# A change to a kernel

A Trainium2 kernel in Tile. Each change is traced through the code before it is run; then its result is given, and at the end why.

## The inputs

From the reference program:

~~~python
D_MODEL = 1024
BATCH = 1
SEQ = 1024
DEPTH = 1
N_HEADS = 8
N_KV_HEADS = 2
HEAD_DIM = 64
ATTN_WIDTH = N_HEADS * HEAD_DIM
KV_WIDTH = N_KV_HEADS * HEAD_DIM
WINDOW = 128
ATTN_BLOCK = 128
CONV_CH = 512
CONV_WIDTH = 31
Q_END = ATTN_WIDTH
K_END = Q_END + KV_WIDTH
V_END = K_END + KV_WIDTH
CONV_END = V_END + 2 * CONV_CH
IN_WIDTH = CONV_END + 2 * D_MODEL
N_EXPERTS = 32
TOP_K = 4
D_EXPERT = D_MODEL
SWIGLU_ALPHA = 1.702
SWIGLU_LIMIT = 7.0
MOE_BLOCK = 128
LN_EPS = 1e-5
DEEPNORM_ALPHA = (2 * DEPTH) ** 0.25
DEEPNORM_BETA = (8 * DEPTH) ** -0.25
kernel_name = "hybrid_swa_sink_conformer_moe_deepnorm"
_drawn_inputs = setup_inputs
def setup_inputs(seed: int = 0) -> dict:
    key = jax.random.key(seed)
    ks = jax.random.split(key, 24)
    def nrm(k, shape, scale):
        return jax.random.normal(k, shape, jnp.float32) * scale
    x = nrm(ks[0], (BATCH, SEQ, D_MODEL), 1.0)
    col_scale = jnp.ones((IN_WIDTH,), jnp.float32).at[K_END:V_END].set(DEEPNORM_BETA)
    w_in = nrm(ks[1], (DEPTH, D_MODEL, IN_WIDTH), D_MODEL ** -0.5) * col_scale
    b_in = nrm(ks[2], (DEPTH, IN_WIDTH), 0.02)
    attn_sinks = nrm(ks[3], (DEPTH, N_HEADS), 0.5)
    w_attn_br = nrm(ks[4], (DEPTH, ATTN_WIDTH, D_MODEL), ATTN_WIDTH ** -0.5 * DEEPNORM_BETA)
    conv_w = nrm(ks[5], (DEPTH, CONV_WIDTH, CONV_CH), CONV_WIDTH ** -0.5)
    conv_b = nrm(ks[6], (DEPTH, CONV_CH), 0.02)
    conv_ln_g = 1.0 + nrm(ks[7], (DEPTH, CONV_CH), 0.02)
    conv_ln_b = nrm(ks[8], (DEPTH, CONV_CH), 0.02)
    w_conv_br = nrm(ks[9], (DEPTH, CONV_CH, D_MODEL), CONV_CH ** -0.5 * DEEPNORM_BETA)
    b_conv_br = nrm(ks[10], (DEPTH, D_MODEL), 0.02)
    w_o = nrm(ks[11], (DEPTH, D_MODEL, D_MODEL), D_MODEL ** -0.5 * DEEPNORM_BETA)
    ln1_g = 1.0 + nrm(ks[12], (DEPTH, D_MODEL), 0.02)
    ln1_b = nrm(ks[13], (DEPTH, D_MODEL), 0.02)
    w_router = nrm(ks[14], (DEPTH, D_MODEL, N_EXPERTS), D_MODEL ** -0.5)
    b_router = nrm(ks[15], (DEPTH, N_EXPERTS), 0.01)
    w_up = nrm(ks[16], (DEPTH, N_EXPERTS, D_MODEL, 2 * D_EXPERT), D_MODEL ** -0.5)
    b_up = nrm(ks[17], (DEPTH, N_EXPERTS, 2 * D_EXPERT), 0.02)
    w_down = nrm(ks[18], (DEPTH, N_EXPERTS, D_EXPERT, D_MODEL), D_EXPERT ** -0.5 * DEEPNORM_BETA)
    b_down = nrm(ks[19], (DEPTH, N_EXPERTS, D_MODEL), 0.02)
    ln2_g = 1.0 + nrm(ks[20], (DEPTH, D_MODEL), 0.02)
    ln2_b = nrm(ks[21], (DEPTH, D_MODEL), 0.02)
    return {"x": x, "w_in": w_in, "b_in": b_in, "attn_sinks": attn_sinks, "w_attn_br": w_attn_br,
            "conv_w": conv_w, "conv_b": conv_b, "conv_ln_g": conv_ln_g, "conv_ln_b": conv_ln_b,
            "w_conv_br": w_conv_br, "b_conv_br": b_conv_br, "w_o": w_o, "ln1_g": ln1_g, "ln1_b": ln1_b,
            "w_router": w_router, "b_router": b_router, "w_up": w_up, "b_up": b_up,
            "w_down": w_down, "b_down": b_down, "ln2_g": ln2_g, "ln2_b": ln2_b}
def setup_inputs(seed=0):
    import zlib
    import numpy as np
    out = dict(_drawn_inputs(seed))
    spreads = {}
    factors = {'b_in': 5.049,
     'attn_sinks': 8.0,
     'conv_b': 5.464,
     'conv_ln_g': 7.29,
     'conv_ln_b': 8.0,
     'b_conv_br': 3.73,
     'b_router': 4.316,
     'b_up': 8.0,
     'b_down': 6.532,
     'ln2_g': 2.951,
     'ln2_b': 2.749}
    for name, (base, spread) in spreads.items():
        noise = np.random.default_rng([zlib.crc32(name.encode()), seed]).standard_normal(out[name].shape)
        drawn = base * np.exp(spread * noise) if base else spread * noise
        out[name] = jnp.asarray(drawn.astype(out[name].dtype))
    for name, factor in factors.items():
        out[name] = (out[name] * factor).astype(out[name].dtype)
    return out
~~~

## The kernel

This version passes the check below. Parts that the changes do not touch are left out, as marked.

~~~python
import math
from contextlib import ExitStack
import concourse.bass as bass
import concourse.tile as tile
from concourse import mybir
from concourse.masks import make_identity
from concourse._compat import with_exitstack
F32 = mybir.dt.float32
F32R = mybir.dt.float32r
BF16 = mybir.dt.bfloat16
I32 = mybir.dt.int32
U32 = mybir.dt.uint32
# ... lines 13 to 17 left out
P = 128
S = 1024
D = 1024
NB = 8
KC = 8
NE = 32
TOPK = 4
# ... lines 25 to 30 left out
LIM = 7.0
SWA = 1.702
SIGC = float(1.0 / (1.0 + math.exp(-SWA * LIM)))
NPX = 64
NSL = 24
COLS = 6
LNK = 0
SPL = (1, 0)
FIRST = 3
NORD = 7
MID = 16
T_AT, RT, LOG, SEL = (18, 22), 2, 6, 9
TQ = 9
TA, TB, TC, TD, TE = 0, 2, 3, 7, 2
# ... lines 45 to 54 stand in the diff
                              conv_w, conv_b, conv_ln_g, conv_ln_b, w_conv_br, b_conv_br, w_o, ln1_g,
                              ln1_b, w_router, b_router, w_up, b_up, w_down, b_down, ln2_g, ln2_b, out):
    nc = tc.nc
    x, w_in, b_in = x[0], w_in[0], b_in
    w_attn_br, w_conv_br, w_o = w_attn_br[0], w_conv_br[0], w_o[0]
    conv_w, w_router = conv_w[0], w_router[0]
    w_up, b_up, w_down, b_down = w_up[0], b_up[0], w_down[0], b_down[0]
    out = out[0]
    const = ctx.enter_context(tc.tile_pool(name="const", bufs=1))
    dram = ctx.enter_context(tc.tile_pool(name="dram", bufs=1, space=DRAM))
    ident = const.tile([P, P], F32, name="ident")
    make_identity(nc, ident)
    eps_t = const.tile([P, 1], F32, name="eps_t")
    nc.vector.memset(eps_t, EPS)
    hd = dram.tile([S + P, D], F32, name="hd")
    yd = dram.tile([S + P, D], F32, name="yd")
    bud = {w: dram.tile([NE, 2 * D], F32, name=f"bud{w}") for w in (P, 32)}
    xti = dram.tile([P, 2], I32, name="xti")
    tab = dram.tile([NE * TR, 2], F32, name="tab")
    def split(hi, lo, src):
        nc.scalar.activation(hi, src, AF.Copy)
        nc.vector.tensor_tensor(lo, src, hi.bitcast(F32), op=ALU.subtract)
    def mm3(o, ah, al, bh, bl, start, stop):
        nc.tensor.matmul(o, ah, bh, start=start, stop=False)
        nc.tensor.matmul(o, ah, bl, start=False, stop=False)
        nc.tensor.matmul(o, al, bh, start=False, stop=stop)
    def acc(name):
        return ps.tile([P, 512], F32, name=name, tag="acc", bufs=5)
# ... lines 83 to 101 stand in the diff
            self.aT = {}
            self.ys = {}
            self.brow = {}
        def t(self, tag, name, shape, dt=F32, bufs=2):
            return mo.tile(list(shape), dt, name=f"{self.pfx}{name}", tag=tag, bufs=bufs)
        def fetch(self, row=None):
# ... lines 108 to 120 stand in the diff
            w = self.blocks[i][0]
            xg = self.xg[i] = self.t("xg", f"xg{i}", [P, D], bufs=XG)
            nc.gpsimd.indirect_dma_start(out=xg[:w, :], out_offset=None, in_=hd[:, :],
# ... lines 124 to 134 stand in the diff
                    nc.tensor.transpose(t[:, k * w:(k + 1) * w], self.xg[i][:w, (k0 + k) * P:(k0 + k + 1) * P],
                                        ident[:w, :w])
                tv = t[:, :n * w].rearrange("p (k t) -> p k t", k=n)
                if len(self.x[i]) == 2:
                    split(self.x[i][0][:, k0:k0 + n, :], self.x[i][1][:, k0:k0 + n, :], tv)
                else:
                    nc.scalar.activation(self.x[i][0][:, k0:k0 + n, :], tv, AF.Copy)
        def load(self, s):
            ev = self.ev()
            self.raw[s], self.held[s] = [], []
            for h in range(2):
                raw = self.wslot(s, f"w{s}{h}")
                if s < 8:
                    v, k = s // 4, 2 * (s % 4) + h
                    src = w_up[bass.ds(ev, 1), k * P:(k + 1) * P, v * S:(v + 1) * S]
                else:
                    src = w_down[bass.ds(ev, 1), (s - 8) * 256:(s - 7) * 256, :].rearrange(
                        "e (p j) n -> p (e j) n", j=2)[:, h, :]
                nc.sync.dma_start(raw, src)
                self.raw[s].append(raw)
        def wslot(self, s, name, dt=F32):
            early = [j for j in wfree if (j in wraw) == (name[0] == "w")]
            i = early[0] if early else wfree[0]
            wfree.remove(i)
            wraw.discard(i)
            self.held[s].append(i)
            return mo.tile([P, D], dt, name=f"{self.pfx}{name}", tag=f"W{i}", bufs=1)
        def split_w(self, s, h):
            if self.split:
                hi = self.wslot(s, f"h{s}{h}", F32R)
                lo = self.wslot(s, f"l{s}{h}", F32R)
                split(hi, lo, self.raw[s][h])
                if not self.keep:
                    wraw.add(self.held[s][0])
                    wfree.append(self.held[s].pop(0))
# ... lines 170 to 181 stand in the diff
                        "e (g n) -> e g n", g=ng)
                    for g in range(ng):
                        nc.gpsimd.dma_start(bg[g * w:(g + 1) * w], src[:, g].to_broadcast([w, 8 * w]))
        def bias_of(self, u):
            if u in self.brow:
# ... lines 187 to 215 stand in the diff
                            for g in range(ng):
                                if s < 8 and w == 32:
                                    rhs = b.rearrange("p (a f b t) -> p a b f t", a=2, b=2, t=2)[:, g // 2, g % 2]
                                else:
                                    rhs = b[:, g * 8 * w:(g + 1) * 8 * w]
                                nc.tensor.matmul(self.acc[i][0][g * w:(g + 1) * w, :8 * w], a[:, k, :], rhs,
# ... lines 222 to 280 stand in the diff
        wctx = ExitStack()
        wp = wctx.enter_context(tc.tile_pool(name="wp", bufs=2))
        ps = dctx.enter_context(tc.tile_pool(name="ps", bufs=1, space=PSUM))
        dctx.enter_context(tc.manual_schedule())
        def slot(tag, name, dt=F32, shape=(P, S)):
            return dn.tile(list(shape), dt, name=name, tag=tag)
        def mmps(name):
            return ps.tile([P, 512], F32, name=name, tag="mm", bufs=3)
        def tmp(name, shape=(P, S)):
            return wp.tile(list(shape), F32, name=name, tag="tmp", bufs=4)
        XH = [slot(f"X{k}", f"xh{k}", F32R) for k in range(KC)]
        XL = [slot(f"X{8 + k}", f"xl{k}", F32R) for k in range(KC)]
        halves = [slice(0, 512), slice(512, 1024)]
        class Unit:
            def __init__(self, name, srcs, nk, y, post):
                self.name, self.srcs, self.nk, self.y, self.post_of = name, srcs, nk, y, post
            def load(self):
                self.raw = wp.tile([P, self.nk, P], F32, name="wraw" + self.name, tag="wraw", bufs=2)
                for dst, src in self.srcs:
                    nc.sync.dma_start(self.raw[dst], src)
            def split(self):
                self.wh = wp.tile([P, self.nk, P], F32R, name="wh" + self.name, tag="wh")
                self.wl = wp.tile([P, self.nk, P], F32R, name="wl" + self.name, tag="wl")
                split(self.wh, self.wl, self.raw)
# ... lines 305 to 315 left out
        def in_cols(*cols):
            n = P // len(cols)
            return [((slice(None), slice(None), slice(i * n, (i + 1) * n)),
                     w_in[:, c0:c0 + n].rearrange("(k p) n -> p k n", p=P)) for i, c0 in enumerate(cols)]
        U = []
        xin = []
        def load_x(b):
            t = slot(f"O{b}", f"xin{b}")
            nc.sync.dma_start(t, x[b * P:(b + 1) * P, :])
            xin.append(t)
        QM = dn.tile([P, KC, S], F32, name="qkv", tag="QM")
# ... lines 327 to 341 left out
        def post_q(c):
            def post(h, sl, t):
                nc.scalar.activation(Q[c][:, sl], t, AF.Identity, bias=bq[:, c:c + 1])
            return post
        def post_k(h, sl, t):
            nc.scalar.activation(KT[:, sl], t, AF.Identity, bias=bin_c(4))
        vf = []
        def post_v(h, sl, t):
            if h == 0:
                vf.append(tmp("v"))
            nc.scalar.activation(vf[0][:, sl], t, AF.Identity, bias=bin_c(5))
        A, SG = [], {}
        def post_ug(c):
            def post(h, sl, t):
                if h == 0:
                    SG[c] = tmp(f"sg{c}")
                nc.scalar.activation(SG[c][:, sl], t, AF.Sigmoid, bias=bin_c(10 + c))
# ... lines 359 to 364 left out
        GT, M, GB = {}, [], {}
        def post_ga(c):
            def post(h, sl, t):
                if h == 0:
                    GT[c] = tmp(f"gt{c}")
                nc.scalar.activation(GT[c][:, sl], t, AF.Sigmoid, bias=bin_c(14 + c))
            return post
        def post_ya(c):
            def post(h, sl, t):
                if not M:
                    M.append(dn.tile([P, KC, S], F32, name="merged", tag="QM"))
                nc.vector.tensor_tensor(M[0][:, c, sl], t, GT[c][:, sl], op=ALU.mult)
            return post
        def post_gb(c):
            def post(h, sl, t):
                if h == 0:
                    GB[c] = slot(f"O{c}", f"gb{c}")
                nc.scalar.activation(GB[c][:, sl], t, AF.Sigmoid, bias=bin_c(22 + c))
# ... lines 383 to 390 left out
        cols = lambda c: slice(c * P, (c + 1) * P)
        U.append(Unit("uk", in_cols(Q_END), KC, X, post_k))
        U.append(Unit("uvv", in_cols(K_END), KC, X, post_v))
        for c in range(4):
            U.append(Unit(f"ug{c}", in_cols(V_END + 512 + c * P), KC, X, post_ug(c)))
            U.append(Unit(f"uv{c}", in_cols(V_END + c * P), KC, X, post_uv(c)))
            if c == 0:
                for q in range(4):
                    U.append(Unit(f"uq{q}", in_cols(q * 64, (q + 4) * 64), KC, X, post_q(q)))
        ga = [Unit(f"ga{c}", in_cols(C_END + c * P), KC, X, post_ga(c)) for c in range(KC)]
        for c in range(KC):
            ya = Unit(f"ya{c}", [(slice(g * 64, (g + 1) * 64), w_attn_br[g * 256:(g + 1) * 256, cols(c)]
# ... lines 403 to 405 left out
        for c in range(KC):
            U.append(Unit(f"gb{c}", in_cols(C_END + D + c * P), KC, X, post_gb(c)))
        for c in range(KC):
            U.append(Unit(f"yb{c}", [(slice(None), w_conv_br[:, cols(c)].rearrange("(c p) n -> p c n", p=P))], 4,
                          lambda: (ZH, ZL), post_yb(c)))
        def ahead(i):
            if i + 2 < len(U):
                U[i + 2].load()
            if i + 1 < len(U):
                U[i + 1].split()
# ... lines 416 to 438 left out
        for c in range(4):
            a = slot(f"A{c}", f"a{c}", shape=(P, PAD + S))
            nc.gpsimd.memset(a[:, :PAD], 0.0)
            A.append(a)
# ... lines 443 to 450 left out
        for t in (hd, yd):
# ... lines 452 to 460 left out
        nc.vector.tensor_copy(swap[:, 0:64], ident[:, 64:128])
        nc.vector.tensor_copy(swap[:, 64:128], ident[:, 0:64])
        def columns():
            t = ps.tile([P, 512], F32, name="pcol_ps", tag="o", bufs=1)
            nc.tensor.transpose(t[:, :50], prow, ident[:50, :50])
            nc.vector.tensor_copy(pcol, t[:, :50])
            t = ps.tile([P, 512], F32, name="cw_ps", tag="pt", bufs=2)
            for c in range(4):
                nc.tensor.transpose(t[:, c * CW:(c + 1) * CW], cwr[:, c * P:(c + 1) * P], ident[:CW, :CW])
# ... lines 470 to 478 left out
        for q in range(2):
            qs = slice(q * 256, (q + 1) * 256)
            ts = [ps.tile([P, 2, 256], F32, name=f"xT0{q}{j}", tag=tag, bufs=n)
                  for j, (tag, n) in enumerate(banks[4 * q:4 * q + 4])]
            for i in range(2):
                for k in range(KC):
                    nc.tensor.transpose(ts[k // 2][:, k % 2, i * P:(i + 1) * P], xin[2 * q + i][:, k * P:(k + 1) * P],
                                        ident)
            for j in range(4):
                for k in (2 * j, 2 * j + 1):
                    nc.scalar.activation(XH[k][:, qs], ts[j][:, k % 2, :], AF.Copy)
# ... lines 490 to 492 left out
                if q == SPL[0] and j == SPL[1]:
                    U[0].split()
        U[0].mm(0, {COLS: columns})
        for k in range(KC):
            t = ps.tile([P, 512], F32, name=f"xT1{k}", tag=("s", "pt")[k % 2], bufs=2)
            for i in range(4):
                nc.tensor.transpose(t[:, i * P:(i + 1) * P], xin[4 + i][:, k * P:(k + 1) * P], ident)
            split(XH[k][:, halves[1]], XL[k][:, halves[1]], t)
# ... lines 501 to 507 left out
        def conv_taps():
            for c in range(4):
                C.append(slot(f"C{c}", f"c{c}"))
# ... lines 511 to 530 left out
        def keys(b):
            k0 = max(b - 1, 0) * P
            return k0, (b + 1) * P - k0
        def scores(b, cs=(0, 2)):
            k0, W = keys(b)
# ... lines 536 to 542 left out
            for c0 in cs:
                t = [ps.tile([P, 2, 256], F32, name=f"s{b}{c0}{g}", tag="s", bufs=2) for g in range(2)]
                for c in range(2):
                    for g in range(2):
                        gs = slice(g * 64, (g + 1) * 64)
                        nc.tensor.matmul(t[g][:, c, :W], Q[c0 + c][gs, b * P:(b + 1) * P], KT[gs, k0:k0 + W],
# ... lines 549 to 553 left out
        def softmax(b):
            k0, W = keys(b)
            mx, nm, es, dsum = [wp.tile([P, 8], F32, name=f"{n}{b}", tag=n) for n in ("mx", "nm", "es", "dsum")]
            for j in range(2):
                nc.vector.tensor_reduce(mx[:, 4 * j:4 * j + 4], SC[b][j][:, :, :W], axis=AX.X, op=ALU.max)
# ... lines 559 to 563 left out
            for j in range(8):
                nc.scalar.activation(sc[j][:, :W], sc[j][:, :W], AF.Exp, bias=nm[:, j:j + 1],
                                     accum_out=dsum[:, j:j + 1])
            DS[b] = es, dsum
        def normalise(b):
            k0, W = keys(b)
# ... lines 570 to 574 left out
        class Values:
            def __init__(self, b):
                self.b = b
                self.k0, W = keys(b)
                self.nk = W // P
                self.ot = ps.tile([P, 512], F32, name=f"o{b}", tag="o", bufs=1)
                self.js = [(kc, g) for kc in range(self.nk) for g in range(2)]
            def pT(self, j):
                if j < len(self.js):
                    kc, g = self.js[j]
                    pt = ps.tile([P, 512], F32, name=f"pt{self.b}{kc}{g}", tag="pt", bufs=2)
                    for c in range(4):
                        nc.tensor.transpose(pt[:, c * P:(c + 1) * P], SC[self.b][2 * c + g][:, kc * P:(kc + 1) * P],
                                            ident)
                    nc.scalar.activation(PT[j], pt, AF.Copy)
            def pv(self, j):
                for kc, g in self.js[j:j + 2]:
                    nc.tensor.matmul(self.ot[g * 64:(g + 1) * 64, :], VT[:, self.k0 // P + kc, g * 64:(g + 1) * 64],
                                     PT[j + g], start=kc == 0, stop=kc == self.nk - 1)
            def hooks(self):
                steps = (lambda: self.pT(0), lambda: self.pT(1), lambda: self.pT(2),
                         lambda: (self.pT(3), self.pv(0)), lambda: self.pv(2))
                return dict(zip(V_AT, steps))
            def split(self):
                for c in range(4):
                    nc.scalar.activation(OH[c][:, cols(self.b)], self.ot[:, cols(c)], AF.Copy)
# ... lines 601 to 606 left out
        for h in range(2):
            t = ps.tile([P, 512], F32, name=f"vT{h}", tag="pt", bufs=2)
            for i in range(4):
                nc.tensor.transpose(t[:, i * P:(i + 1) * P], vf[0][:, (4 * h + i) * P:(4 * h + i + 1) * P], ident)
            nc.scalar.activation(VT[:, 4 * h:4 * h + 4, :], t.rearrange("p (b d) -> p b d", b=4), AF.Copy)
        for b in range(NB + 1):
# ... lines 613 to 620 left out
            U[i].mm(1, dict(zip(S_AT, (lambda: scores(b + 1, (0,)), lambda: scores(b + 1, (2,)))))
# ... lines 622 to 625 left out
            if b:
                v.split()
# ... lines 628 to 632 left out
        wide = {}
        def ln_sums():
            taps(4 * CW)
            sm = wide["s"] = tmp("csum")
# ... lines 637 to 640 left out
        def parts(n):
            wide[n, "h"], wide[n, "l"] = slot("O6", f"{n}h", F32R), slot("O7", f"{n}l", F32R)
            src = wide[n] if n == "s" else wide["q", 0]
            split(wide[n, "h"], wide[n, "l"], src)
        def ln_total(n, key, name):
            for h, sl in enumerate(halves):
                t = ps.tile([P, 512], F32, name=f"{name}{h}", tag="s", bufs=2)
                nc.tensor.matmul(t, onesr, wide[n, "h"][:, sl], start=True, stop=False)
                nc.tensor.matmul(t, onesr, wide[n, "l"][:, sl], start=False, stop=True)
                wide[key, h] = t
        def ln_center():
            for h, sl in enumerate(halves):
                for c in range(4):
                    nc.vector.tensor_tensor(C[c][:, sl], C[c][:, sl], wide["m", h], op=ALU.subtract)
        def ln_squares():
            for c in range(4):
                sq = wide["q", c] = tmp(f"sq{c}")
                nc.scalar.activation(sq, C[c], AF.Square)
        def ln_sumsq():
            sm = wide["q", 0]
            for c in range(1, 4):
                nc.vector.tensor_tensor(sm, sm, wide["q", c], op=ALU.add)
            parts("v")
        def ln_rstd():
            rs = wide["r"] = tmp("rs")
            for h, sl in enumerate(halves):
                nc.scalar.activation(rs[:, sl], wide["v", h], AF.Sqrt, bias=eps_t)
# ... lines 668 to 670 left out
        def swish(c):
            g_, b_ = pcol[:, 34 + c:35 + c], pcol[:, 38 + c:39 + c]
            sg = tmp(f"zs{c}")
            nc.scalar.activation(sg, C[c], AF.Sigmoid, bias=b_, scale=g_)
            z = tmp(f"z{c}")
            nc.vector.tensor_scalar(z, C[c], g_, b_, op0=ALU.mult, op1=ALU.add)
            nc.vector.tensor_tensor(z, z, sg, op=ALU.mult)
            zh, zl = slot(f"A{c}", f"zh{c}", F32R), slot(f"C{c}", f"zl{c}", F32R)
            split(zh, zl, z)
            ZH.append(zh)
            ZL.append(zl)
# ... lines 682 to 688 left out
        def load_wo(k):
            wraws[k] = wp.tile([P, D], F32, name=f"wo{k}", tag="tmp", bufs=4)
# ... lines 691 to 695 left out
        def split_wo(k):
            wh, wl = slot(f"X{k}", f"woh{k}", F32R), slot(f"X{8 + k}", f"wol{k}", F32R)
            split(wh, wl, wraws.pop(k))
            WH.append(wh)
            WL.append(wl)
# ... lines 701 to 711 left out
        for c in range(KC):
            i = 38 + c
            ahead(i)
            if c + 2 < KC:
# ... lines 716 to 725 left out
        M = M[0]
        wctx.close()
        wp = dctx.enter_context(tc.tile_pool(name="wp2", bufs=2, reuse_waits="tile"))
        rt = ctx.enter_context(tc.tile_pool(name="rt", bufs=1, side="right", reuse_waits="tile"))
        LG = []
        for i, ap in enumerate((ln1_g, ln1_b)):
            row = slot(f"C{i}", f"lrow{i}", shape=(1, D))
# ... lines 733 to 735 left out
            LG.append(bc)
# ... lines 737 to 744 left out
        for g in range(4):
            nc.gpsimd.memset(g32[g * 32:(g + 1) * 32], float(g))
            nc.gpsimd.memset(g64[g * 32:(g + 1) * 32], float(g // 2))
        before = rt.tile([P, P], BF16, name="before")
        nc.gpsimd.memset(before, 1.0)
        nc.gpsimd.affine_select(before, before, pattern=[[1, P]], compare_op=ALU.is_gt, fill=0.0, base=0,
                                channel_multiplier=-1)
        onesb = rt.tile([P, P], BF16, name="onesb")
        nc.gpsimd.memset(onesb, 1.0)
        IDX = (rt.tile([P, NE, 4, 2], F32, name="slt"), rt.tile([P, NE, 4], I32, name="gi"),
               rt.tile([P, NE, 4], I32, name="si"))
        REC = wp.tile([P, NB, TOPK, 2], F32, name="rec", tag="rec", bufs=1)
        for b in range(NB):
            nc.gpsimd.tensor_scalar(REC[:, b, :, 0], prt.to_broadcast([P, TOPK]), float(b * P), None, op0=ALU.add)
        ids = rt.tile([1, NE], I32, name="ids")
# ... lines 760 to 768 stand in the diff
            nc.gpsimd.tensor_tensor(id4, id4, ident[:, g * NE:(g + 1) * NE], op=ALU.add)
        ida = wp.tile([P, P], F32, name="ida", tag="ida", bufs=1)
        nc.gpsimd.tensor_scalar(ida, ident, ALPHA, None, op0=ALU.mult)
        wr = slot("C2", "wr", shape=(P, KC, NE))
        nc.sync.dma_start(wr, w_router.rearrange("(k p) e -> p k e", p=P))
        brow = wp.tile([1, NE], F32, name="brow0", tag="brow0", bufs=1)
        nc.sync.dma_start(brow, b_router)
        brt = slot("A2", "brt", shape=(P, NE))
        nc.gpsimd.partition_broadcast(brt, brow)
        bdr, bd = slot("O4", "bdr"), slot("O7", "bd", F32R)
        for g in range(3):
            nc.sync.dma_start(bdr[g * NE:(g + 1) * NE, :], b_down)
        MSK = slot("A3", "MSK", BF16, (P, NB, NE))
        CM = wp.tile([P, NB + 1, NE], BF16, name="CM", tag="CM", bufs=1)
        RGT = slot("C3", "RGT", F32R, (P, NB, P))
        MS, ST, RG, WO, YB, DST = {}, {}, {}, {}, {}, {}
        def wo_split(b):
            MS[b] = tuple(wp.tile([P, KC, P], F32R, name=f"m{a}{b}", tag=f"w{a}") for a in "hl")
            split(MS[b][0], MS[b][1], M[:, :, b * P:(b + 1) * P])
        def wo_mm(b, h, mid={}):
# ... lines 789 to 791 left out
            for ml, W in ((MS[b][0], WH), (MS[b][0], WL), (MS[b][1], WH)):
                for k in range(KC):
                    nc.tensor.matmul(t, ml[:, k, :], W[k][:, sl], start=n == 0, stop=n == 3 * KC - 1)
# ... lines 795 to 804 left out
        def ln1(b, mid=None):
# ... lines 806 to 809 left out
            nc.scalar.activation(rstd, mv[:, 1:2], AF.Sqrt, bias=eps_t)
# ... lines 811 to 820 left out
        def route_T(b, is_=range(2)):
            if 0 in is_:
                HT[b] = slot(f"O{2 + b % 2}", f"hT{b}", shape=(P, KC, P))
            hT = HT[b]
            for i in is_:
                t = ps.tile([P, 512], F32, name=f"hTp{b}{i}", tag="s", bufs=2)
                for k in range(4):
                    nc.tensor.transpose(t[:, k * P:(k + 1) * P], HB[b][:, (4 * i + k) * P:(4 * i + k + 1) * P], ident)
                nc.scalar.activation(hT[:, 4 * i:4 * i + 4, :], t.rearrange("p (k t) -> p k t", k=4), AF.Copy)
        def route(b):
            hT = HT.pop(b)
            t = ps.tile([P, 512], F32, name=f"lgp{b}", tag="o", bufs=1)
            for k in range(KC):
                g = slice(k % 4 * NE, (k % 4 + 1) * NE)
# ... lines 835 to 838 left out
        def select(b):
# ... lines 840 to 844 left out
            ng, ex, es = sm(b, "ng", [1]), sm(b, "ex", [TOPK]), sm(b, "esum", [1])
            nc.vector.max(top, lgt)
            nc.vector.tensor_scalar(ng, top[:, 0:1], -1.0, None, op0=ALU.mult)
            nc.scalar.activation(ex, top[:, :TOPK], AF.Exp, bias=ng, accum_out=es)
# ... lines 849 to 853 left out
            nc.vector.tensor_reduce(mk, e4.rearrange("p k e -> p e k"), axis=AX.X, op=ALU.add)
# ... lines 855 to 860 left out
        def rank(b):
# ... lines 862 to 868 left out
            e4r, rk, dst = sm(b, "e4r", [TOPK, NE]), sm(b, "rk", [TOPK]), sm(b, "dst", [TOPK], I32)
            nc.vector.tensor_tensor(e4r, e4, t[:, None, :NE].to_broadcast([P, TOPK, NE]), op=ALU.mult)
            nc.vector.tensor_reduce(rk, e4r, axis=AX.X, op=ALU.add)
            nc.vector.scalar_tensor_tensor(dst, tif, float(TR), rk, op0=ALU.mult, op1=ALU.add)
            RG[b], DST[b] = e4, dst
        def place(b):
            for k in range(TOPK):
                nc.gpsimd.indirect_dma_start(out=tab[:, :], out_offset=bass.IndirectOffsetOnAxis(
                    ap=DST[b][:, k:k + 1], axis=0), in_=REC[:, b, k, :], in_offset=None)
        def weigh(b):
# ... lines 879 to 882 left out
            nc.vector.tensor_reduce(gt, e4g.rearrange("p k e -> p e k"), axis=AX.X, op=ALU.add)
            eng = nc.gpsimd if b < NB - 2 else nc.vector
            eng.tensor_copy(rg[:, 0:2, :], gt[:, None, :].to_broadcast([P, 2, NE]))
            eng.tensor_tensor(rg[:, 2, :], gt, rg[:, 0, :].bitcast(F32), op=ALU.subtract)
            RG[b] = rg
        def ranks_T(b):
            n = 3 * NE
            t = ps.tile([P, 512], F32, name=f"rgp{b}", tag="o", bufs=1)
            nc.tensor.transpose(t[:n, :P], RG[b].rearrange("p g e -> p (g e)").bitcast(F32), ident)
            nc.scalar.activation(RGT[:n, b, :], t[:n, :P], AF.Copy)
# ... lines 893 to 895 left out
        def y_init(b):
            yi = slot("O3" if b == NB - 1 else f"O{4 + b % 2}", f"yi{b}")
            for h, sl in enumerate(halves):
                nc.vector.scalar_tensor_tensor(yi[:, sl], HB[b][:, sl], ALPHA, YB[b, h], op0=ALU.mult, op1=ALU.add)
            (nc.sync if b < NB - 3 else nc.scalar).dma_start(yd[b * P:(b + 1) * P, :], yi)
        def y_ps(b, tag):
            for h, sl in enumerate(halves):
# ... lines 903 to 905 left out
        def y_out(b):
            yi = slot(f"O{4 + b % 2}", f"yi{b}")
            for h, sl in enumerate(halves):
                nc.scalar.activation(yi[:, sl], YB[b, h], AF.Copy)
            nc.scalar.dma_start(yd[b * P:(b + 1) * P, :], yi)
# ... lines 911 to 917 left out
        def order():
            t = OR["t"]
            krow, kcol, cmp = small("krow", [NE, NE]), small("kcol", [NE, 1]), small("cmp", [NE, NE])
            nc.vector.scalar_tensor_tensor(krow, t[:NE, 0:NE], float(NE), rev[:NE], op0=ALU.mult, op1=ALU.add)
            nc.vector.scalar_tensor_tensor(kcol, t[:NE, NE:NE + 1], float(NE), rcol, op0=ALU.mult, op1=ALU.add)
            nc.vector.tensor_scalar(cmp, krow, kcol, None, op0=ALU.is_gt)
            erank = OR["rank"] = small("erank", [NE, 1])
            nc.vector.tensor_reduce(erank, cmp, axis=AX.X, op=ALU.add)
        def order_onehot():
            nc.vector.tensor_scalar(o2, iota0[:NE], OR["rank"], None, op0=ALU.is_equal)
        rcol = small("rcol", [NE, 1])
        nc.gpsimd.tensor_scalar(rcol, prt[:NE], -1.0, float(NE - 1), op0=ALU.mult, op1=ALU.add)
        bcol = small("bcol", [NE, 2, P])
        nc.gpsimd.tensor_copy(bcol[:, 1, :], prt[:NE].to_broadcast([NE, P]))
        gated = [0]
        def expert_of(j):
            ev = {}
            def value(eng=None):
                key = gated[0], eng
                if key not in ev:
# ... lines 938 to 944 stand in the diff
        for b in range(NB):
            last = b == NB - 1
            if 1 <= b < NB - 2:
                wo_load(b + 2)
            wo_mm(b, 0, dict(zip(T_AT, (lambda: route_T(b - 1, (0,)), lambda: route_T(b - 1, (1,))))) if b else {})
            wo_post(b, 0)
            if b == 1:
                nc.scalar.activation(bd[:3 * NE], bdr[:3 * NE], AF.Copy)
                nc.gpsimd.tensor_tensor(bd[NE:2 * NE], bdr[NE:2 * NE], bd[NE:2 * NE].bitcast(F32), op=ALU.subtract)
            if not last:
                wo_split(b + 1)
            sel = {RT: lambda: ranks_T(b - 2) if b > 1 else None, LOG: lambda: route(b - 1), SEL: lambda: select(b - 1)} if b else {}
            if not last:
# ... lines 958 to 982 left out
        nc.scalar.activation(ids, t[0:1, 64:64 + NE], AF.Copy)
# ... lines 984 to 1007 left out
    wfree, wraw = list(range(NSL)), set()
    with tc.manual_schedule():
# ... lines 1010 to 1013 left out
        pos = {(e.pfx, s): g for g, (e, s) in enumerate(G)}
        nloaded = 0
        nsplit = 0
        def fits(g):
# ... lines 1018 to 1020 left out
            for t in range(g + 1, total):
                while t >= 0 and q < min(2 * t + AHEAD, 2 * total):
# ... lines 1023 to 1025 left out
                    if e.split:
# ... lines 1027 to 1029 left out
                        free += not e.keep
                    q += 1
                if t >= 0:
                    e = G[t][0]
                    free += (6 if e.keep else 4) if e.split else 2
# ... lines 1035 to 1046 left out
        def overflow():
# ... lines 1048 to 1051 left out
            nc.vector.tensor_tensor(over, t[:, 0:NE], capr, op=ALU.subtract)
# ... lines 1053 to 1055 left out
            for m in range(1, S // P):
                nc.vector.scalar_tensor_tensor(nx, over, float(m * P), nx, op0=ALU.is_gt, op1=ALU.add)
# ... lines 1058 to 1065 left out
            nc.vector.tensor_reduce(xcol[:, 1:2], cum2, axis=AX.X, op=ALU.add)
            nc.vector.tensor_tensor(cum, cum, nx, op=ALU.subtract)
            nc.vector.scalar_tensor_tensor(cum, cum, -float(P), capr, op0=ALU.mult, op1=ALU.add)
            nc.vector.tensor_scalar(nx, iota0, xcol[:, 1:2], None, op0=ALU.is_equal)
            nc.vector.tensor_tensor(idr, idr, nx, op=ALU.mult)
            nc.vector.tensor_reduce(xcol[:, 0:1], idr, axis=AX.X, op=ALU.add)
            nc.vector.tensor_tensor(cum, cum, nx, op=ALU.mult)
            nc.vector.tensor_reduce(xcol[:, 2:3], cum, axis=AX.X, op=ALU.add)
            nc.vector.scalar_tensor_tensor(xcol[:, 2:3], prt, float(P), xcol[:, 2:3], op0=ALU.mult, op1=ALU.add)
            nc.vector.scalar_tensor_tensor(xcol[:, 1:2], xcol[:, 0:1], float(TR), xcol[:, 2:3], op0=ALU.mult, op1=ALU.add)
            nc.vector.tensor_scalar(xcol[:, 1:2], xcol[:, 1:2], float(NE * TR - P), None, op0=ALU.min)
# ... lines 1077 to 1082 left out
        def at(g, f, *a):
            todo.setdefault(g, []).append((f, a))
        blocks = [(e, i) for e in ex for i in range(e.nb)]
        g0 = {e.pfx: pos[e.pfx, 0] for e in ex}
        tpos = [g0[e.pfx] - 2 - e.nb + i for e, i in blocks]
        for n, e in enumerate(ex):
            p = g0[e.pfx] - 4 * (n % 2)
# ... lines 1090 to 1092 left out
            for v in range(2):
                q = pos[e.pfx, 4 * v]
# ... lines 1095 to 1100 left out
            for i in range(e.nb):
                at(pos[e.pfx, 4 + i], e.act_T, 0, i)
                at(pos[e.pfx, 8 + (i > 0)], e.act_T, 1, i)
                at(pos[e.pfx, 11], e.scale_out, i)
            at(pos[e.pfx, 11] + 2, e.scatter)
        for n, (e, i) in enumerate(blocks):
            if n >= XG:
                f = g0[e.pfx] // 24 * 24
                at(max(tpos[n - XG], f - 12), e.gather, i)
        for n, (e, i) in enumerate(blocks):
            if e is not ex[0]:
                at(tpos[n], e.x_T, i)
        def behind(g):
            for f, a in sorted(todo.pop(g, ()), key=lambda fa: rank_of.index(fa[0].__name__)):
# ... lines 1115 to 1118 left out
        for e, i in blocks[:XG]:
# ... lines 1120 to 1127 left out
        for g in sorted(g for g in todo if g < 0):
            behind(g)
        nc.vector.tensor_copy(bcol[:, 0, :], ccol[0:NE].to_broadcast([NE, P]))
        for g, (e, s) in enumerate(G):
            split_ahead(g)
            e.mm(s, (lambda i: e.x_T(i) if i else None) if g == 0 else None)
            if g == 200:
                overflow()
            load_ahead(g)
            behind(g)
        for g in sorted(todo):
            behind(g)
    nxv = nc.values_load(nxi[0:1, 0:1], min_val=0, max_val=NPX)
    with tc.For_i(0, nxv, 1) as it:
        xe = mo.tile([1, 2], I32, name="xe", tag="xe")
        nc.sync.dma_start(xe, xti[bass.ds(it, 1), :])
# ... lines 1144 to 1150 stand in the diff
        e.x_T(0)
        for s in range(12):
            e.load(s)
            e.mm(s)
            if s in (3, 7):
                for u in (s // 2 - 1, s // 2):
                    e.load_row(u)
                    e.bias_of(u)
                e.swiglus(s // 4)
                e.act_T(s // 4, 0)
        e.scale_out(0)
        e.scatter()
    mctx.close()
    fin = ctx.enter_context(tc.tile_pool(name="fin", bufs=2, reuse_waits="tile"))
    FY, LG2 = [], []
    for b in range(NB):
        FY.append(fin.tile([P, D], F32, name=f"fy{b}", tag="fy", bufs=8))
        nc.sync.dma_start(FY[b], yd[b * P:(b + 1) * P, :])
        if b < 2:
            row = fin.tile([1, D], F32, name=f"l2row{b}", tag=f"l2row{b}", bufs=1)
            nc.scalar.dma_start(row, (ln2_g, ln2_b)[b])
            bc = fin.tile([P, D], F32, name=f"l2bc{b}", tag=f"l2bc{b}", bufs=1)
            nc.gpsimd.partition_broadcast(bc, row)
            LG2.append(bc)
    for b in range(NB):
# ... lines 1176 to 1182 left out
        nc.scalar.activation(rstd, mv[:, 1:2], AF.Sqrt, bias=eps_t)
        nc.vector.reciprocal(rstd, rstd)
        for c in range(2) if b >= NB - 2 else (None,):
            cs = slice(None) if c is None else slice(c * 512, (c + 1) * 512)
# ... lines 1187 to 1189 left out
            else:
                nc.scalar.activation(y[:, cs], y[:, cs], AF.Copy, scale=rstd)
# ... lines 1192 to 1196 left out
_OUTS = [((1, S, D), 'float32')]
def kernel(**inputs):
# ... lines 1199 to 1205 left out
    for name in _INS:
        a = _np.ascontiguousarray(inputs[name])
        arrays[f"in_{name}_dram"] = a
        args.append(nc.dram_tensor(f"in_{name}_dram", a.shape, _mybir.dt.from_np(a.dtype), kind="ExternalInput").ap())
    for i, (shape, dtype) in enumerate(_OUTS):
        dt = _mybir.dt.from_np(_np.dtype(dtype))
        args.append(nc.dram_tensor(f"out_{i}_dram", shape, dt, kind="ExternalOutput").ap())
# ... lines 1213 to 1216 left out
~~~

## The check

Each version is built for the chip and then run in the instruction-level simulator with its race detector on. The run must end, and the outputs must be finite and agree with the reference within bounds. A version can fail by a data race, a semaphore race, a deadlock, NaN or inf, wrong values, a read of memory that it has not written, or a refusal by the build. The simulator fills memory that was never written with NaN and refuses most reads of bytes that still belong to an earlier tile. Tile gives a tile its slot at its first write; tiles of one tag take their slots in the order in which the code first writes them, while other ready work may be reordered; a deadlock over slots is found when the kernel is built.

## Change 1, to the kernel above

~~~diff
--- before.py
+++ after.py
@@ -45,10 +45,12 @@
 AHEAD = 6
 BROW, BC, ACTB, XG = 2, 3, 3, 3
 V_AT, S_AT = (2, 3, 4, 5, 7), (0, 3)
-CAPS = [320, 288, 256, 256, 256, 256, 192, 192, 192, 160, 160, 160, 160, 128, 128, 128,
-        128, 128, 128, 96, 96, 96, 96, 96, 96, 64, 64, 64, 64, 64, 64, 64]
-PAIRS = [(6, 31), (1, 30), (13, 19), (2, 29), (9, 14), (7, 20), (21, 22), (0, 28), (15, 23), (3, 27), (10, 16), (8, 24),
-         (11, 17), (4, 26), (12, 18), (5, 25)]
+WIDTHS = [(128, 128, 64), (128, 128, 32), (124, 124), (120, 120), (116, 116), (112, 112), (120, 64), (120, 64), (112, 64),
+          (128, 32), (120, 32), (120, 32), (112, 32), (120,), (112,), (112,), (112,), (112,), (112,), (96,), (88,), (80,),
+          (76,), (72,), (64,), (64,), (64,), (64,), (64,), (64,), (64,), (64,)]
+CAPS = [sum(ws) for ws in WIDTHS]
+PAIRS = [(6, 31), (1, 30), (13, 19), (2, 29), (9, 14), (3, 28), (20, 21), (0, 27), (15, 22), (4, 26), (10, 16), (8, 23),
+         (11, 17), (7, 24), (12, 18), (5, 25)]
 TR = 9 * P
 @with_exitstack
 def kernel_body(ctx: ExitStack, tc: tile.TileContext, x, w_in, b_in, attn_sinks, w_attn_br,
@@ -83,19 +85,19 @@
     def trp(name):
         return ps.tile([P, 512], F32, name=name, tag="tr", bufs=3)
     class Expert:
-        def __init__(self, pfx, cap, ev, idx, fast=True):
-            self.pfx, self.cap, self.ev = pfx, cap, ev
+        def __init__(self, pfx, widths, ev, idx, fast=True):
+            self.pfx, self.ev = pfx, ev
             self.m, self.gi, self.si = idx
-            full, rest = divmod(cap, P)
-            self.blocks = [(P, i * P) for i in range(full)]
-            c = full * P
-            for w in (64, 32):
-                if rest & w:
-                    self.blocks.append((w, c))
-                    c += w
+            self.blocks, c = [], 0
+            for w in widths:
+                self.blocks.append((w, c))
+                c += w
             self.nb = len(self.blocks)
-            self.split = fast and full > 0
-            self.keep = any(w < P for w, c in self.blocks)
+            self.ng = [P // w if w in (32, 64) else 1 for w in widths]
+            self.np = [w * g for w, g in zip(widths, self.ng)]
+            self.wide = [g == 1 for g in self.ng]
+            self.split = fast and any(self.wide)
+            self.keep = not all(self.wide)
             self.raw, self.held, self.hi, self.lo, self.bias = {}, {}, {}, {}, {}
             self.xg, self.x = {}, {}
             self.act = {}
@@ -108,13 +110,13 @@
             if row is None:
                 row = self.ev(nc.gpsimd) * TR
             for i, (w, c) in enumerate(self.blocks):
-                for g in range(P // w):
+                for g in range(self.ng[i]):
                     nc.gpsimd.dma_start(self.m[g * w:(g + 1) * w, i, :], tab[bass.ds(row + c, w), :])
         def indices(self):
             r = slice(0, self.nb)
             nc.vector.tensor_copy(self.gi[:, r], self.m[:, r, 0])
             for i, (w, c) in enumerate(self.blocks):
-                if w < P:
+                if not self.wide[i]:
                     nc.vector.tensor_scalar(self.si[:, i:i + 1], self.m[:, i, 0:1], float(P // w),
                                             (g32 if w == 32 else g64), op0=ALU.mult, op1=ALU.add)
         def gather(self, i):
@@ -124,11 +126,12 @@
                                          in_offset=bass.IndirectOffsetOnAxis(ap=self.gi[:w, i:i + 1], axis=0))
         def x_T(self, i):
             w = self.blocks[i][0]
-            if w == P and self.split:
-                self.x[i] = tuple(self.t(f"x{a}{w}", f"x{a}{i}", [P, KC, w], F32R) for a in "hl")
+            tw = P if self.wide[i] else w
+            if self.wide[i] and self.split:
+                self.x[i] = tuple(self.t(f"x{a}{tw}", f"x{a}{i}", [P, KC, w], F32R) for a in "hl")
             else:
-                self.x[i] = (self.t(f"xh{w}", f"xr{i}", [P, KC, w]),)
-            n = 4 if w == P else 8
+                self.x[i] = (self.t(f"xh{tw}", f"xr{i}", [P, KC, w]),)
+            n = 4 if self.wide[i] else 8
             for k0 in range(0, KC, n):
                 t = trp(f"{self.pfx}xt{i}{k0}")
                 for k in range(n):
@@ -170,12 +173,12 @@
                 self.hi.setdefault(s, []).append(hi)
                 self.lo.setdefault(s, []).append(lo)
         def load_row(self, u):
-            if any(w == P for w, c in self.blocks):
+            if any(self.wide):
                 row = self.brow[u] = self.t("brow", f"br{u}", [1, 512], bufs=BROW)
                 nc.gpsimd.dma_start(row, bud[P][bass.ds(self.ev(nc.gpsimd), 1), u * 512:(u + 1) * 512])
         def load_bias(self, v):
             for i, (w, c) in enumerate(self.blocks):
-                if w < P:
+                if not self.wide[i]:
                     ng = P // w
                     bg = self.bias[v, i] = self.t(f"bg{w}", f"bg{i}{v}", [P, 8 * w])
                     src = bud[P if w == 64 else 32][bass.ds(self.ev(nc.gpsimd), 1), v * S:(v + 1) * S].rearrange(
@@ -187,29 +190,29 @@
                 bc = self.t("bc", f"bc{u}", [P, 512], bufs=BC)
                 nc.gpsimd.partition_broadcast(bc, self.brow.pop(u))
                 for i, (w, c) in enumerate(self.blocks):
-                    if w == P:
+                    if self.wide[i]:
                         self.bias[u // 2, i, u % 2] = bc
         def mm(self, s, before=None):
             if s < 8 and s % 4 == 0 or s == 8:
-                self.acc = [[acc(f"{self.pfx}{'d' if s == 8 else 'u'}{s}{i}{h}") for h in range(2 if w == P else 1)]
+                self.acc = [[acc(f"{self.pfx}{'d' if s == 8 else 'u'}{s}{i}{h}") for h in range(1 + self.wide[i])]
                             for i, (w, c) in enumerate(self.blocks)]
             raw, hi, lo = self.raw.pop(s), self.hi.pop(s, None), self.lo.pop(s, None)
             for i, (w, c) in enumerate(self.blocks):
                 if before:
                     before(i)
                 lhs = self.x[i] if s < 8 else self.aT[i]
-                ng = P // w
+                ng = self.ng[i]
                 for kk in range(2):
                     k = 2 * (s % 4) + kk if s < 8 else 2 * (s - 8) + kk
                     st, sp = k == 0, k == KC - 1
-                    if w == P and self.split:
+                    if self.wide[i] and self.split:
                         terms = [(lhs[0], hi[kk]), (lhs[0], lo[kk]), (lhs[1], hi[kk])]
                     else:
                         terms = [(lhs[0], raw[kk])]
-                    if w == P:
+                    if self.wide[i]:
                         for h in range(2):
                             for j, (a, b) in enumerate(terms):
-                                nc.tensor.matmul(self.acc[i][h], a[:, k, :], b[:, h * 512:(h + 1) * 512],
+                                nc.tensor.matmul(self.acc[i][h][:w], a[:, k, :], b[:, h * 512:(h + 1) * 512],
                                                  start=st and j == 0, stop=sp and j == len(terms) - 1)
                     else:
                         for j, (a, b) in enumerate(terms):
@@ -222,59 +225,68 @@
                                                  start=st and j == 0, stop=sp and j == len(terms) - 1)
             wfree.extend(self.held.pop(s))
         def swiglu(self, v, i, h=0):
-            w = self.blocks[i][0]
-            n = min(512, 8 * w)
+            w, np = self.blocks[i][0], self.np[i]
+            n = 512 if self.wide[i] else 8 * w
             if h == 0:
-                self.act[v, i] = self.t(f"act{w}", f"act{i}{v}", [P, 4 * w], bufs=ACTB if w == P else 2)
-            tt = self.t("t", f"t{v}{i}{h}", [P, n])
-            nc.vector.tensor_tensor(tt, self.acc[i][h][:, :n], self.bias[(v, i, h) if w == P else (v, i)], op=ALU.add)
-            sg = self.t("sg", f"sg{v}{i}{h}", [P, n // 2])
+                self.act[v, i] = (self.t("act128", f"act{i}{v}", [P, 512], bufs=ACTB) if self.wide[i] else
+                                  self.t(f"act{w}", f"act{i}{v}", [P, 4 * w]))
+            tt = self.t("t", f"t{v}{i}{h}", [P, n])[:np]
+            b = self.bias[(v, i, h) if self.wide[i] else (v, i)]
+            nc.vector.tensor_tensor(tt, self.acc[i][h][:np, :n], b[:np], op=ALU.add)
+            sg = self.t("sg", f"sg{v}{i}{h}", [P, n // 2])[:np]
             nc.scalar.activation(sg, tt[:, 0::2], AF.Sigmoid, scale=SWA)
             ln = tt[:, 1::2]
             nc.vector.tensor_scalar(ln, ln, 1.0 - LIM, 1.0 + LIM, op0=ALU.max, op1=ALU.min)
             nc.vector.scalar_tensor_tensor(ln, tt[:, 0::2], LIM, ln, op0=ALU.min, op1=ALU.mult)
-            nc.vector.scalar_tensor_tensor(self.act[v, i][:, h * 256:h * 256 + n // 2], sg, SIGC, ln, op0=ALU.min,
+            nc.vector.scalar_tensor_tensor(self.act[v, i][:np, h * 256:h * 256 + n // 2], sg, SIGC, ln, op0=ALU.min,
                                            op1=ALU.mult)
         def swiglus(self, v):
-            for i, (w, c) in enumerate(self.blocks):
-                for h in range(2 if w == P else 1):
+            for i in range(self.nb):
+                for h in range(1 + self.wide[i]):
                     self.swiglu(v, i, h)
         def act_T(self, v, i):
             w = self.blocks[i][0]
+            tw = P if self.wide[i] else w
             if v == 0:
-                if w == P and self.split:
-                    self.aT[i] = tuple(self.t(f"a{a}{w}", f"a{a}{i}", [P, KC, w], F32R) for a in "hl")
+                if self.wide[i] and self.split:
+                    self.aT[i] = tuple(self.t(f"a{a}{tw}", f"a{a}{i}", [P, KC, w], F32R) for a in "hl")
                 else:
-                    self.aT[i] = (self.t(f"ah{w}", f"ar{i}", [P, KC, w]),)
+                    self.aT[i] = (self.t(f"ah{tw}", f"ar{i}", [P, KC, w]),)
             t = trp(f"{self.pfx}aT{i}{v}")
-            nq = w // 32
             k0 = 4 * v
-            av = self.act[v, i].rearrange("p (g f j) -> p g j f", f=P, j=min(w // 32, 2))
-            for q in range(nq):
-                nc.tensor.transpose(t[:, q * P:(q + 1) * P], av[:, q // 2, q % 2, :] if w == P else av[:, 0, q, :],
-                                    ident)
-            if w == 64:
-                tv = t[:, :2 * P].rearrange("p (j g t) -> p g j t", j=2, g=2)
-                dst = [a[:, k0:k0 + 4, :].rearrange("p (g j) t -> p g j t", g=2) for a in self.aT[i]]
+            dst = [a[:, k0:k0 + 4, :] for a in self.aT[i]]
+            if self.wide[i]:
+                av = self.act[v, i].rearrange("p (g f j) -> p g j f", f=P, j=2)
+                for q in range(4):
+                    nc.tensor.transpose(t[:, q * w:(q + 1) * w], av[:w, q // 2, q % 2, :], ident[:w, :w])
+                tv = t[:, :4 * w].rearrange("p (k t) -> p k t", t=w)
             else:
-                tv = t[:, :nq * P].rearrange("p (k t) -> p k t", t=w)
-                dst = [a[:, k0:k0 + 4, :] for a in self.aT[i]]
+                nq = w // 32
+                av = self.act[v, i].rearrange("p (f j) -> p j f", j=nq)
+                for q in range(nq):
+                    nc.tensor.transpose(t[:, q * P:(q + 1) * P], av[:, q, :], ident)
+                if w == 64:
+                    tv = t[:, :2 * P].rearrange("p (j g t) -> p j g t", j=2, g=2)
+                    dst = [a.rearrange("p (g j) t -> p j g t", g=2) for a in dst]
+                else:
+                    tv = t[:, :P].rearrange("p (k t) -> p k t", t=w)
             if len(dst) == 2:
                 split(dst[0], dst[1], tv)
             else:
                 nc.scalar.activation(dst[0], tv, AF.Copy)
         def scale_out(self, i):
-            w = self.blocks[i][0]
-            n = D * w // P
-            ys = self.ys[i] = self.t(f"ys{w}", f"ys{i}", [P, n])
+            w, np = self.blocks[i][0], self.np[i]
+            n = D // self.ng[i]
+            ys = self.t("ys128" if self.wide[i] else f"ys{w}", f"ys{i}", [P, n])
+            self.ys[i] = ys[:np]
             for h, a in enumerate(self.acc[i]):
                 m = min(n, 512)
-                nc.scalar.activation(ys[:, h * m:(h + 1) * m], a[:, :m], AF.Copy, scale=self.m[:, i, 1:2])
+                nc.scalar.activation(ys[:np, h * m:(h + 1) * m], a[:np, :m], AF.Copy, scale=self.m[:np, i, 1:2])
         def scatter(self):
-            for i, (w, c) in enumerate(self.blocks):
-                nc.gpsimd.indirect_dma_start(out=yd.rearrange("t (c d) -> (t c) d", c=P // w),
+            for i, np in enumerate(self.np):
+                nc.gpsimd.indirect_dma_start(out=yd.rearrange("t (c d) -> (t c) d", c=self.ng[i]),
                                              out_offset=bass.IndirectOffsetOnAxis(
-                                                 ap=(self.gi if w == P else self.si)[:, i:i + 1], axis=0),
+                                                 ap=(self.gi if self.wide[i] else self.si)[:np, i:i + 1], axis=0),
                                              in_=self.ys.pop(i), in_offset=None, compute_op=ALU.add)
     with ExitStack() as dctx:
         dn = dctx.enter_context(tc.tile_pool(name="dn", bufs=1))
@@ -760,9 +772,8 @@
         ids2 = rt.tile([1, NE], I32, name="ids2")
         nxi = rt.tile([1, 1], I32, name="nxi")
         capr = rt.tile([P, NE], F32, name="capr")
-        for c in sorted(set(CAPS)):
-            i, n = CAPS.index(c), CAPS.count(c)
-            nc.gpsimd.memset(capr[:, i:i + n], float(c))
+        for i, c in enumerate(CAPS):
+            nc.gpsimd.memset(capr[:, i:i + 1], float(c))
         id4 = wp.tile([P, NE], F32, name="id4", tag="id4", bufs=1)
         nc.gpsimd.tensor_copy(id4, ident[:, 0:NE])
         for g in range(1, P // NE):
@@ -938,7 +949,7 @@
                     src = (ids, ids2)[gated[0]]
                     ev[key] = (eng or nc.sync).value_load(src[0:1, j:j + 1], min_val=0, max_val=NE - 1)
                 return ev[key]
-            return Expert(f"p{j}", CAPS[j], value, [t[:, j] for t in IDX])
+            return Expert(f"p{j}", WIDTHS[j], value, [t[:, j] for t in IDX])
         ex = [expert_of(j) for pair in PAIRS for j in pair]
         wo_load(2)
         wo_split(0)
@@ -1144,7 +1155,7 @@
         ev = {n: n.value_load(xe[0:1, 0:1], min_val=0, max_val=NE - 1) for n in (nc.sync, nc.gpsimd)}
         row = nc.gpsimd.value_load(xe[0:1, 1:2], min_val=0, max_val=NE * TR - P)
         idx = [mo.tile([P, 4, 2], F32, name="xm", tag="xm"), mo.tile([P, 4], I32, name="xgi", tag="xgi"), None]
-        e = Expert("x", P, lambda eng=nc.sync: ev[eng], idx, fast=False)
+        e = Expert("x", (P,), lambda eng=nc.sync: ev[eng], idx, fast=False)
         e.fetch(row)
         e.indices()
         e.gather(0)
~~~

### Trace

1. Hunks in order.
 - Constants: `WIDTHS` replaces the hand-written `CAPS`. `PAIRS` is renumbered.
 - Constructor: blocks come from widths. New fields are `ng`, `np` and `wide`, and `split`/`keep` are derived from them.
 - `fetch`/`indices`: the replica count is `self.ng[i]`. This touches `m` (the tile `slt`), `gi` and `si`.
 - `x_T`: tags `xh128`/`xl128` now hold tiles `[P, KC, w]`.
 - `load_row`, `load_bias`, `bias_of`: the test becomes `wide`.
 - `mm`: the accumulator is cut to `[:w]`. Tag `acc` has 5 PSUM banks.
 - `swiglu`: partition cuts `[:np]` on `t`, `sg`, `act128` and the bias.
 - `act_T`: transposes of `w` rows into tag `tr`.
 - `scale_out`, `scatter`: cut to `np` rows.
 - `capr`: one memset per column.
 - `expert_of` and the overflow `Expert("x", (P,), ...)`: new argument.

2. Table counts. `WIDTHS` has 9 entries down to `(112, 64)`, 4 with a 32 block (13), `(120,)` (14), five `(112,)` (19), then 96, 88, 80, 76, 72 (24) and eight 64s (32). Sums are 320, 288, 248, 240, 232, 224, 184, 184, 176, 160, 152, 152, 144, 120, 112..., so they never rise, and the total is 4308. `PAIRS` read out names each of 0 to 31 once. `NE` = 32 agrees.

3. Does the overflow still fit? Each expert's extra blocks number at most count/128 rounded up, so at most 4096/128 + 32 = 64, which equals `NPX`. An extra block starts at cap + 128m below count, which is at most 1024, so it ends below 1152 = `TR`. Caps that are not multiples of 32 only shift DRAM rows. `capr` columns 0 to 31 are all written, one each.

4. PSUM banks. `range(1 + self.wide[i])` gives 2 for a wide block and 1 otherwise. `(128, 128, 64)`: 5 of 5. `(124, 124)`: 4. `(120, 64)`: 3. Pair (8, 23): 3 + 2 = 5. Pair (0, 27): 5 + 1 exceeds five, so the second expert's tile takes a bank only after a release. The schedule of `G` is left out, but a 320-cap expert paired with a 64-cap one already needed 5 + 1 in the old list, and index 0's blocks are unchanged. No new bank demand arises there.

5. Transposes with w = 124. `x_T`: the input is `self.xg[i][:124, ...]`, the identity is `ident[:124, :124]`, and output columns k*124 to (k+1)*124 end at 496 of 512. The view is `t[:, :4*w]`, split as (k t), and every column read was written. `act_T`: q = 0 to 3, input `av[:124, q // 2, q % 2, :]`, where p (g f j) has g=2, f=128, j=2, making 512. The output k order is 2g + j, as before. With w = 76 it ends at column 304. All 128 output partitions are written.

6. Matmul. For w = 124, `a[:, k, :]` has 124 columns and the output `self.acc[i][h][:124]` is 124 partitions by 512, one bank. The Trainium skill's PSUM page says that a matmul sets written bits over whole 32-partition quadrants and leaves the inactive rows' data. Is anything in rows 124 to 127 used later? `swiglu` reads `[:np, :n]` and `scale_out` reads `a[:np, :m]`, with np = 124, so no.

7. Elementwise stages. `tt` and `sg` are slices `[:np]`, the bias is `b[:np]` from a partition broadcast of 128 rows, and `act` is written in `[:np]` and read in `[:w]`. For narrow blocks np = 64*2 or 32*4 = 128, so all partitions are covered. In the narrow `act_T`, "p (f j) -> p j f" with w=64 has j=2 and f=128, giving 256 = 4w. With w=32 it has j=1 and f=128. Both orders match the old ones. In `scatter`, `ys[:np]` pairs with `gi[:np]`, and wide `ng` = 1 gives c=1.

8. Index tiles. `fetch` runs `for g in range(self.ng[i])` and writes `self.m[g * w:(g + 1) * w, i, :]`. The old loop covered 128/w replicas with w in 128, 64, 32, hence always partitions 0 to 127. First expert in `ex` is 6, `(120, 64)`: block 0 has `ng` = 1 and writes `m[0:120, 0, :]`, while block 1 writes 0:64 and 64:128. Expert 2, `(124, 124)`: writes 0:124 twice. Last of the narrower wide ones, expert 23, `(76,)`: writes 0:76.

9. Who reads them? `nc.vector.tensor_copy(self.gi[:, r], self.m[:, r, 0])` is unchanged and carries no partition cut. For expert 6 it reads `m[0:128, 0:2, 0]`, so rows 120 to 127 of block 0 are read. Does anything else write them? Each expert has its own slice, `t[:, j] for t in IDX`, so no other expert fills them. `slt` is created by `rt.tile([P, NE, 4, 2], F32, name="slt")`, and the printed lines up to `REC` and `ids` show no memset of it. Some lines near the end of the dense stage are left out. The copy's limit `r = slice(0, self.nb)` confines reads to fetched blocks, which fits a tile that is never cleared.

10. Does the harm stay hidden? The values land in `gi[120:128]`, and `gather` uses `gi[:w]` and `scatter` uses `[:np]`, so outputs are untouched. The read itself still occurs: those bytes are either never written or left by a tile of the closed `wp` pool. Either is refused by the check. In `indices`, the `si` branch is only for narrow blocks, whose rows are all loaded. `scale=self.m[:np, i, 1:2]` is cut correctly.

11. Remaining: the overflow expert is `(P,)`, with a full fetch of `xm` and `split` false, so it uses tag `xh128` as before. Weight slots: experts such as `(88,)` now split. The lines of `fits` key on `e.split` and `e.keep`, which remain consistent, though part of that code is not printed.

12. Weighing. Layouts, banks and overflow arithmetic hold. The one fault is the full-partition copy in `indices` over rows that `fetch` no longer fills. It is met on every schedule, at expert 6's indices, before any expert result. The forecast is a refused read of unwritten or stale bytes. The reservation is an unseen memset of `slt`.

Verdict before the run: it reads memory that it has not written, or goes out of bounds (chance of passing: 22 in 100).

### Result

The version read memory that it had not written, or went out of bounds.

~~~text
RuntimeError: Attempt to read data for sbuf tensor slt_3627 (id: 337) accessed memory that's potentially conflicting with
  - wo4_3339 (line 702, id: 293)
~~~

## Trying a fix

Steps 8 to 10 found this fault. `slt_3627` is the tile behind `self.m`; `wo4_3339`, from line 702, is the earlier tile whose bytes remain in rows that `fetch` skips. Each copy into `gi` must stop at its block's `np` rows.

~~~diff
--- before.py
+++ after.py
@@ -114,7 +114,7 @@
                     nc.gpsimd.dma_start(self.m[g * w:(g + 1) * w, i, :], tab[bass.ds(row + c, w), :])
         def indices(self):
-            r = slice(0, self.nb)
-            nc.vector.tensor_copy(self.gi[:, r], self.m[:, r, 0])
             for i, (w, c) in enumerate(self.blocks):
+                n = self.np[i]
+                nc.vector.tensor_copy(self.gi[:n, i:i + 1], self.m[:n, i, 0:1])
                 if not self.wide[i]:
                     nc.vector.tensor_scalar(self.si[:, i:i + 1], self.m[:, i, 0:1], float(P // w),
~~~

Each copy now reads exactly the `np` rows that `fetch` fills: 120 for block 0 of expert 6, 128 for its narrow block. `gather` and `scatter` read no more rows of `gi` than that. The expert has at most three such copies, and no tile is added. A second fault could still show in the experts' arithmetic, which the first one hid, but the printed partition cuts agree, so passing is likely. Chance of passing: 85 in 100.

The patched version passed the check.

The run confirms that `indices` no longer reads rows that `fetch` leaves out, and that nothing behind that read fails the check; the patched version was not run on a chip. The patch cures the fault and keeps the whole change. It gives up the single copy per expert for one copy per block. No other printed place needs the same cut: the overflow block of `(P,)` fills all 128 rows of `xm`.

## Why change 1 failed

The rule is the checker's: it refuses most reads of bytes that still belong to an earlier tile, this copy's included, whether or not the values are used. Before the change, `range(P // w)` with w of 128, 64 or 32 filled all 128 rows of each block, and that protected the uncut copy.

A chip would not be harmed: `gather` uses `gi[:w]`, `scatter` uses `[:np]`, and `si` is computed only for fully fetched narrow blocks (not run).

The trace in hindsight. The forecast was right. Steps 8 and 9 decided it, by setting the rows written by `fetch` against the uncut copy in `indices`; step 10's reading that no output uses the stray rows also holds in the code.

Step 8 is false in "expert 23, `(76,)`: writes 0:76". Counting `WIDTHS` from 0, 96 is index 19, so 76 is index 22 and expert 23 is `(72,)`, writing 0:72. The finding does not depend on it.

Step 9's doubt about an unseen memset of `slt` is settled by the message, as is step 10's choice between unwritten and stale bytes: they are stale. Step 12's placing of the fault at expert 6 rests on left-out lines, since the message names no expert. Step 11's view of `fits` does too, though the patched version passed with that code unchanged. No second fault appeared.

To carry over. When a change narrows the partitions that a load fills, list every reader of that tile and compare its partition range with the new one, including a bulk copy that the diff leaves untouched and whose extra rows nobody uses.
